# A change to a kernel

A Trainium2 kernel in raw Bass. Each change is traced through the code before it is run; then its result is given, and at the end why.

## The inputs

From the reference program:

~~~python
D_MODEL = 1024
BATCH = 1
SEQ = 512
DEPTH = 1
HGRN_HEADS = 4
HGRN_DK = 128
HGRN_DV = 128
HGRN_WIDTH = HGRN_HEADS * HGRN_DV
HGRN_CHUNK = 64
ATT_HEADS = 8
ATT_DH = 64
ATT_WIDTH = ATT_HEADS * ATT_DH
IDX_HEADS = 8
IDX_DIM = 64
TOPK_MAX = 256
Q_BLOCK = 128
N_BUCKETS = 32
MAX_DISTANCE = 128
MIX_WIDTH = HGRN_WIDTH + ATT_WIDTH
FFN_HIDDEN = -(-8 * D_MODEL // (3 * 256)) * 256
EPS = 1e-6
PROJ_SIZES = (HGRN_HEADS * HGRN_DK,
              HGRN_HEADS * HGRN_DK,
              HGRN_WIDTH,
              HGRN_WIDTH,
              ATT_WIDTH,
              ATT_WIDTH,
              ATT_WIDTH,
              IDX_HEADS * IDX_DIM,
              IDX_DIM,
              IDX_HEADS)
PROJ_TOTAL = sum(PROJ_SIZES)
PROJ_SPLITS = tuple(int(v) for v in np.cumsum(PROJ_SIZES)[:-1])
kernel_name = "hymba_hgrn2_dsa_sandwich_block"
_drawn_inputs = setup_inputs
def setup_inputs(seed: int = 0) -> dict:
    key = jax.random.key(seed)
    ks = jax.random.split(key, 14)
    f32 = jnp.float32
    n = lambda k, shape, s: jax.random.normal(k, shape, f32) * s
    return {
        "x": n(ks[0], (BATCH, SEQ, D_MODEL), 1.0),
        "w_in": n(ks[1], (DEPTH, D_MODEL, PROJ_TOTAL), D_MODEL ** -0.5),
        "lb_logits": n(ks[2], (DEPTH + 1, HGRN_HEADS * HGRN_DK), 0.5),
        "hgrn_gnorm": 1.0 + n(ks[3], (DEPTH, HGRN_DV), 0.1),
        "rel_bias": n(ks[4], (N_BUCKETS, ATT_HEADS), 0.5),
        "w_o": n(ks[5], (DEPTH, MIX_WIDTH, D_MODEL), MIX_WIDTH ** -0.5),
        "norm_pre_mix": 1.0 + n(ks[6], (DEPTH, D_MODEL), 0.1),
        "norm_post_mix": 1.0 + n(ks[7], (DEPTH, D_MODEL), 0.1),
        "norm_pre_ffn": 1.0 + n(ks[8], (DEPTH, D_MODEL), 0.1),
        "norm_post_ffn": 1.0 + n(ks[9], (DEPTH, D_MODEL), 0.1),
        "w_gate": n(ks[10], (DEPTH, D_MODEL, FFN_HIDDEN), D_MODEL ** -0.5),
        "w_up": n(ks[11], (DEPTH, D_MODEL, FFN_HIDDEN), D_MODEL ** -0.5),
        "w_down": n(ks[12], (DEPTH, FFN_HIDDEN, D_MODEL), FFN_HIDDEN ** -0.5),
    }
def setup_inputs(seed=0):
    import zlib
    import numpy as np
    out = dict(_drawn_inputs(seed))
    spreads = {}
    factors = {}
    for name, (base, spread) in spreads.items():
        noise = np.random.default_rng([zlib.crc32(name.encode()), seed]).standard_normal(out[name].shape)
        drawn = base * np.exp(spread * noise) if base else spread * noise
        out[name] = __import__('jax').numpy.asarray(drawn.astype(out[name].dtype))
    for name, factor in factors.items():
        out[name] = (out[name] * factor).astype(out[name].dtype)
    return out
~~~

## The kernel

This version passes the check below. Parts that the changes do not touch are left out, as marked.

~~~python
from contextlib import ExitStack
import numpy as np
import concourse.bass as bass
from concourse import mybir
P = 128
F32 = mybir.dt.float32
F32R = mybir.dt.float32r
U32 = mybir.dt.uint32
ALU = mybir.AluOpType
ACT = mybir.ActivationFunctionType
HEADS_A, DK = 4, 128
HEADS_B, DH = 8, 64
# ... lines 13 to 25 left out
def hymba_layer(nc, x, w_in, lb_logits, hgrn_gnorm, rel_bias, w_o, norm_pre_mix, norm_post_mix,
                norm_pre_ffn, norm_post_ffn, w_gate, w_up, w_down, onehot, out):
    _, S, D = x.shape
    F = w_gate.shape[2]
    TB = S // P
    KT = D // P
    FT = F // P
    W = HEADS_A * DK
    TOP = min(TOPK_MAX, S // 4)
    assert (S, D, W, TB, KT, FT, TOP) == (512, 1024, 512, 4, 8, 22, 128)
    CH = KT * 256
    x_d, out_d = x[0], out[0]
    wi, wo, wg, wu, wd = w_in[0], w_o[0], w_gate[0], w_up[0], w_down[0]
    NEAR = 2 * P
    grow = nc.dram_tensor("bias_row", [HEADS_B, S + P], F32, kind="Internal").ap()
    vscr = nc.dram_tensor("odd_v_rows", [TB // 2, P, W], F32, kind="Internal").ap()
    vmir = nc.dram_tensor("odd_v_rows_mirror", [TB // 2, P, W], F32, kind="Internal").ap()
    gscr = nc.dram_tensor("bias_by_distance", [HEADS_B, P, NEAR + P], F32, kind="Internal").ap()
    SEG = {"f": W, "q": 0, "i": 2 * W, "g": 3 * W, "aq": 4 * W, "ak": 5 * W, "av": 6 * W, "iq": 7 * W}
    chunks = [("iq", 0), ("iq", 1), ("ikw", 0)]
    chunks += [(s, c) for s in ("f", "q", "i", "av", "g", "aq", "ak") for c in range(2)]
    J_WO = len(chunks)
    chunks += [("wo", c) for c in range(KT // 2)]
# ... lines 49 to 54 left out
    IKW = DH + HEADS_B
    groups = []
    for j in range(J_WO):
        for m in range(1 if chunks[j][0] == "ikw" else 2):
            groups.append((j, chunks[j][0], chunks[j][1], m))
    first_group = {}
    for g, (j, kind, c, m) in enumerate(groups):
        first_group.setdefault(kind, g)
    LEVELS = [1, 2, 4, 8, 16, 32, 64]
    G_L0 = first_group["i"] + 1
    LEVEL_AT = {G_L0 + l: l for l in range(len(LEVELS))}
    G_DIAG = G_L0 - 1
    G_ENDS, G_OFF, G_REC, G_YNORM, G_YTURN, G_YGATE = (G_L0 + len(LEVELS) + n for n in (0, 1, 2, 4, 8, 9))
    PAIRS = [(c, s) for c in range(TB) for s in range(c)]
    AHEAD = 3
# ... lines 70 to 81 stand in the diff
            return ctx.enter_context(nc.sbuf_tensor(name, shape, dt))
        def sem(name):
            return ctx.enter_context(nc.semaphore(name))
        PS = ctx.enter_context(nc.psum_tensor("PS", [P, 8, 512], F32))
        hT_hi = sb("hT_hi", [P, KT, S], F32R)
        hT_lo = sb("hT_lo", [P, KT, S], F32R)
# ... lines 88 to 90 left out
        N1, N2 = FT * 2 * S, 8448
# ... lines 92 to 94 left out
        with ExitStack() as low:
            low.enter_context(nc.sbuf_tensor("A1_front", [P, 6144], F32))
            QK = low.enter_context(nc.sbuf_tensor("QK", [P, 3, HEADS_B, S], F32R))
# ... lines 98 to 100 left out
        ff = sb("ff", [P, FT, 2, S], F32R)
        A2 = sb("A2", [P, N2])
# ... lines 103 to 106 left out
        iw = sb("iw", [P, TB, HEADS_B])
# ... lines 108 to 111 left out
        lbt = sb("lbt", [P, 2, HEADS_A])
        lbw = sb("lbw", [P, 6, HEADS_A])
        gn = sb("gn", [P, 1])
        eB = sb("eB", [P, HEADS_A, TB])
        top8 = sb("top8", [P, 8])
        far = sb("far", [P, HEADS_B])
        nm = sb("nm", [P, UNITS])
        sm = sb("sm", [P, UNITS])
        rs = sb("rs", [P, HEADS_B])
        def a1(o, n):
            return A1[:, o:o + n]
        QS, QX, KS = QK[:, 0], QK[:, 1], QK[:, 2]
        gT, ya, av = a1(0, 2048), a1(2048, 2048), a1(4096, 2048)
        gain_row, ones_row, iwT = A1[0:1, 4096:5120], A1[0:1, 6144:6144 + P], a1(5120, 512)
        V = a1(6144, 2048)
        Z = [a1(8192, 2048), a1(10240, 2048)]
        A = a1(19456, 2048)
        Vn = a1(21504, 1024).rearrange("p (m n) -> p m n", m=2)
        Sd = a1(12288, 2048).rearrange("p (c n) -> p c n", c=TB)
        So = a1(14336, 3072).rearrange("p (i n) -> p i n", i=len(PAIRS))
        UX, LX = a1(17408, 512), a1(17920, 512)
        xin = a1(18432, 4096).rearrange("p (t d) -> p t d", t=TB)
        rl = [a1(18432, 512), a1(18944, 512), a1(3072, 512)]
# ... lines 135 to 141 stand in the diff
        qT, kT = A2[:, 0:2048], A2[:, 2048:4096]
        x2 = A2[:, 0:4096].rearrange("p (t d) -> p t d", t=TB)
        bT = A2[:, 4096:6144]
        DECAY = {1: bT}
        at = 2048
        for z in LEVELS[1:]:
            DECAY[z] = a1(at, 2048 // z)
            at += 2048 // z
        DECAY[P] = eB[:, :, :].rearrange("p h c -> p (h c)")
        oh_sb, tab, g_sb = A2[0:N_BUCKETS, 4096:4736], A2[0:N_BUCKETS, 4736:4744], A2[0:HEADS_B, 4768:5408]
        gain_mid = A2[:, 4096:6144].rearrange("p (a d) -> p a d", a=2)
        sig = [A2[:, 4096:4608], A2[:, 4608:5120]]
        fraw = [A2[:, 5120:5632], A2[:, 5632:6144]]
        SC = {1: A2[:, 6144:6400], 2: A2[:, 6400:6784], 3: A2[:, 6784:7296]}
# ... lines 156 to 162 stand in the diff
        s_gin = sem("gain_in_landed")
        s_ones = sem("row_of_ones")
        s_gps0 = sem("gain_in_psum")
# ... lines 166 to 171 stand in the diff
        s_lo = sem("w_lo_ready")
        STACKED = [g for g in range(len(groups)) if groups[g][1] in ("iq", "ikw", "aq", "ak")]
        s_rows = sem("row_chunk_used")
        s_sq = sem("square_of_input")
# ... lines 176 to 185 left out
        s_hlo = sem("hT_lo_ready")
# ... lines 187 to 225 left out
        s_qx = sem("query_lo_copied")
        s_qk = sem("logits_psum")
        s_nm = sem("neg_max")
        s_ex = sem("exp_done")
# ... lines 230 to 235 stand in the diff
        s_yb = sem("attention_yT_normed")
        s_yha = sem("recurrent_yT_hi_ready")
        s_yla = sem("recurrent_yT_lo_ready")
        s_yhi = sem("attention_yT_hi_ready")
        s_ylo = sem("attention_yT_lo_ready")
        s_mid = sem("x_and_gains_landed")
# ... lines 242 to 252 left out
        def hb(t, h):
            return t[:, h * S:(h + 1) * S]
        def block_done(i):
            if not 0 <= i - PV_LAG < UNITS:
                return None
            b, h = unit_order[i - PV_LAG]
            return b if h == HEADS_B - 1 and b < TB - 1 else None
        def ends_before(i, lag):
            if not 0 <= i - lag < UNITS:
                return None
# ... lines 263 to 269 stand in the diff
            n = (g - first_group["f"]) * KT - 6
            return range(min(max(n, 0), DOTS), min(max(n + KT, 0), DOTS))
        def level_bank(l, p):
            return 4 + 2 * (l % 2) + p
        def last_of_chunk(g):
            return g + 1 == len(groups) or groups[g + 1][0] != groups[g][0]
        def evacuated(eng, g):
            eng.wait_ge(s_ev[g % 4], g // 4 + 1)
# ... lines 278 to 283 left out
        def turned_to_sbuf(eng, u, copy):
            n = (unit_order[u][0] + 1) * P
            eng.wait_ge(s_ptp, u + 1)
# ... lines 287 to 289 left out
        def used(eng, j):
            if j < J_WO:
                eng.wait_ge(s_proj, sum(g[0] <= j for g in groups))
            elif j < J_FF:
                eng.wait_ge(*((s_wo, TB) if j >= J_FF - 2 else (s_rows, j - J_WO + 1)))
            elif j < J_DN:
                eng.wait_ge(s_gu, 2 * (j - J_FF + 1))
            else:
                eng.wait_ge(s_rows, KT // 2 - 2 + j - J_DN + 1)
        def raw_src(j):
            kind, c = chunks[j]
            if kind == "ikw":
                return wi[:, 8 * W:8 * W + IKW].rearrange("(k p) n -> p k n", p=P)
            if kind in ("wo", "down"):
                src = wo if kind == "wo" else wd
                return src[c * 2 * P:(c + 1) * 2 * P, :].rearrange("(k p) n -> p k n", p=P)
            if kind in ("i", "av"):
                return wi[c * 4 * P:(c + 1) * 4 * P, SEG[kind]:SEG[kind] + W].rearrange("(k p) n -> p k n", p=P)
            src = {"gate": wg, "up": wu}.get(kind, wi)
            lo = c * 256 + SEG.get(kind, 0)
            return src[:, lo:lo + 256].rearrange("(k p) n -> p k n", p=P)
# ... lines 311 to 313 left out
        def raw_view(j):
            if j == J_IKW:
                return raw_ikw.rearrange("p (k n) -> p k n", k=KT)
            return view(raw[:, ring_of(j) % 2, :], j)
        def raw_landed(eng, j):
            if j == J_IKW:
                eng.wait_ge(s_ikw, 16)
            else:
                eng.wait_ge(s_raw[ring_of(j) % 2], 16 * (ring_of(j) // 2 + 1))
# ... lines 323 to 325 left out
        def slot_free(eng, j):
# ... lines 327 to 329 left out
            elif w_slot(j) == 2:
                eng.wait_ge(s_pv, UNITS // 2)
        def w_split(j):
            if w_slot(j) == 2:
                return view(w_x[:, 0, :], j), view(w_x[:, 1, :], j)
            return view(w_hi[:, w_slot(j), :], j), view(w_lo[:, w_slot(j), :], j)
        def view(t, j):
            kind = chunks[j][0]
            if kind == "ikw":
                return t[:, 0:KT * IKW].rearrange("p (k n) -> p k n", k=KT)
            return t.rearrange("p (k n) -> p k n", k={"wo": 2, "down": 2, "i": KT // 2, "av": KT // 2}.get(kind, KT))
# ... lines 341 to 352 left out
        def rows_of(t, z, e):
            return t.rearrange("p (m n u z) -> p m n u z", m=HEADS_A * TB // 2, u=2, z=z)[:, :, :, e, :]
        ctx.enter_context(nc.allow_non_contiguous_dma(reason="lower bounds and group gains go one per partition"))
        block = ctx.enter_context(nc.Block())
# ... lines 357 to 365 stand in the diff
            sp.dma_start(oh_sb, onehot).then_inc(s_small, 16)
            sp.dma_start(far[:, :], rel_bias[N_BUCKETS - 1, :].partition_broadcast(P)).then_inc(s_far, 16)
            for j in range(1, NCH):
                if j == J_IKW:
                    sp.dma_start(raw_view(j), raw_src(j)).then_inc(s_ikw, 16)
                    continue
                if ring_of(j) >= 2:
                    sp.wait_ge(s_lo, j - 2 if j - 2 <= J_IKW else j - 1)
                sp.dma_start(raw_view(j), raw_src(j)).then_inc(s_raw[ring_of(j) % 2], 16)
            for t in range(TB):
                for half in range(2):
                    c = slice(half * 512, (half + 1) * 512)
                    sp.wait_ge(s_fin, 2 * t + half + 1)
                    sp.dma_start(out_d[t * P:(t + 1) * P, c], x2[:, t, c]).then_inc(s_out, 16)
            sp.wait_ge(s_out, 16 * 2 * TB)
        @block.gpsimd
        def _(pool):
# ... lines 383 to 418 left out
            pool.dma_start(gscr, grow[:, S - NEAR:S + P].unsqueeze(1).to_broadcast([HEADS_B, P, NEAR + P])).then_inc(s_gst, 16)
# ... lines 420 to 432 left out
            pool.dma_start(vmir, vscr[:, ::-1, :]).then_inc(s_vm, 16)
            pool.wait_ge(s_vm, 16)
            pool.dma_start(V.rearrange("p (m e n) -> p m e n", e=2, n=W)[:, :, 1, :],
                           vmir.rearrange("m p n -> p m n")).then_inc(s_vr, 16)
# ... lines 437 to 443 stand in the diff
                pool.dma_start(gain_mid[:, a, :], gain[0, :].partition_broadcast(P)).then_inc(s_mid, 16)
            pool.wait_ge(s_ss, norm("hgrn", 0))
            inv_root(16, 16, DK)
            pool.wait_ge(s_rs, norm("hgrn", 0))
# ... lines 448 to 450 left out
            for h in range(HEADS_B):
                evacuated(pool, first_group["aq"] + h // 2)
                pool.tensor_copy(QX[0:DH, h, :], QS[DH:P, h, :].bitcast(F32)).then_inc(s_qx, 1)
                pool.wait_ge(s_qx, h + 1)
            pool.wait_ge(s_bh, 16 * HEADS_B)
            for u in range(UNITS):
# ... lines 457 to 461 left out
                    pool.wait_ge(s_yt, TB)
                if u >= 3:
                    pool.wait_ge(s_nm, u - 2)
                M = M0[:, :] if b == 0 else SC[b]
# ... lines 466 to 475 stand in the diff
                inv_of(4 + k)
                pool.wait_ge(s_ss, norm("ffn", k))
                inv_of(8 + k)
            pool.dma_start(gain_out, norm_post_ffn[0, :].partition_broadcast(P)).then_inc(s_go, 16)
# ... lines 480 to 483 left out
        def _(act):
            def split(j):
                raw_landed(act, j)
                slot_free(act, j)
                act.activation(w_split(j)[0], raw_view(j), ACT.Copy).then_inc(s_hi, 1)
            def turn_hi(n, banks, t):
                act.wait_ge(s_hps, n + 1)
                act.activation(hT_hi[:, :, t * P:(t + 1) * P],
                               PS[:, banks:banks + 2, :].rearrange("p a (k t) -> p (a k) t", t=P),
                               ACT.Copy).then_inc(s_hhi, 1)
            act.dma_start(gain_row, norm_pre_mix).then_inc(s_gin, 16)
            def square_in(t):
                act.wait_ge(s_x[t], 16)
                if t:
                    act.wait_ge(s_sq, t)
                act.activation(ya[:, 0:D], xin[:, t, :], ACT.Square, accum_out=ss[:, t:t + 1]).then_inc(s_sq, 1)
# ... lines 500 to 514 stand in the diff
            turn_hi(3, TURN_BANK[3], 3)
            split(1)
            act.wait_ge(s_gps, 1)
            act.activation(g_sb[:, 0:S], PS[0:HEADS_B, 6, :], ACT.Copy)
            act.activation(g_sb[:, S:S + P], PS[0:HEADS_B, 7, 0:P], ACT.Copy).then_inc(s_gsb, 1)
            act.wait_ge(s_lbm, 1)
            act.activation(lbw[:, 1:3, :], lbt[:, :, :], ACT.Exp).then_inc(s_lbe, 1)
            act.wait_ge(s_gsb, 1)
            act.dma_start(grow, g_sb).then_inc(s_grow, 16)
            def evac(g, heads=(0, 1)):
                j, kind, c, m = groups[g]
# ... lines 526 to 529 left out
                if kind in ("iq", "aq"):
                    if kind == "aq":
                        act.wait_ge(s_o, TB)
                    for e in range(2):
                        scale = -DH ** -0.5 if kind == "aq" else 1.0
                        act.activation(QS[0:DH, 2 * h + e, :], ps[e * DH:(e + 1) * DH, :], ACT.Copy, scale=scale)
                        act.activation(QX[DH:P, 2 * h + e, :], ps[e * DH:(e + 1) * DH, :], ACT.Copy,
                                       scale=scale).then_inc(s_sth, 1)
                elif kind == "ak":
                    for e in heads:
                        act.activation(KS[0:DH, 2 * h + e, :], ps[e * DH:(e + 1) * DH, :], ACT.Copy).then_inc(s_sth, 1)
                elif kind == "ikw":
                    act.wait_ge(s_hx, TB)
                    act.activation(KS[0:DH, 0, :], ps[0:DH, :], ACT.Copy)
                    act.activation(iwT[DH:IKW, :], ps[DH:IKW, :], ACT.Copy).then_inc(s_sth, 2)
                elif kind == "f":
                    if g == first_group["f"]:
                        act.wait_ge(s_grow, 16)
                    act.activation(hb(kT, h), ps, ACT.Sigmoid).then_inc(done, 1)
                elif kind in ("q", "g"):
                    act.activation(hb(qT if kind == "q" else gT, h), ps, ACT.Sigmoid).then_inc(s_sig, 1)
                elif kind == "i":
                    if c == 1:
                        even, odd = (first_group["i"] + 2 * m) % 4, (first_group["i"] + 2 * m + 1) % 4
                        act.activation(V[:, 2 * m * W:(2 * m + 1) * W], PS[:, even, :], ACT.Copy).then_inc(s_ev[even], 1)
                        act.activation(Vn[:, m, :], PS[:, odd, :], ACT.Copy).then_inc(s_ev[odd], 1)
                    if (c, m) == (1, 1):
                        for i in range(4):
                            evacuated(act, first_group["i"] + i)
                        act.dma_start(vscr.rearrange("m p n -> p m n"), Vn).then_inc(s_vs, 16)
                else:
                    for t in (2 * m, 2 * m + 1) if c == 1 else ():
                        b = (first_group["av"] + t) % 4
                        act.activation(av[:, t * W:(t + 1) * W], PS[:, b, :], ACT.Copy).then_inc(s_ev[b], 1)
            def level_operands(l):
# ... lines 565 to 568 left out
                act.activation(late(l).rearrange("p (n z) -> p n z", z=z), upper(A, z)[:, :, 1, :], ACT.Copy)
                for e in range(2):
                    o = act.activation(rows_of(early(l), z, e), early_rows(kT, z, e), ACT.Copy)
                o.then_inc(s_Z, 1)
            def y_hi_a(h):
# ... lines 574 to 576 left out
                act.activation(hT_hi[:, h, :], hb(gT, h), ACT.Copy).then_inc(s_yha, 1)
            def take_sums(b):
# ... lines 579 to 581 left out
                act.activation(y_sb[b % 2], PS[:, 6, :], ACT.Copy).then_inc(s_rsb, 1)
            def y_hi_b(b):
                act.wait_ge(s_yb, b + 1)
                act.activation(hT_hi[:, 4:8, b * P:(b + 1) * P],
                               y_sb[b % 2].rearrange("p (k t) -> p k t", t=P), ACT.Copy).then_inc(s_yhi, 1)
            def attend(i):
                if i < UNITS:
# ... lines 589 to 595 stand in the diff
                if i in Y_A_AT:
                    y_hi_a(Y_A_AT[i])
                b = ends_before(i, 4)
                if b is not None:
                    take_sums(b)
# ... lines 601 to 603 left out
            for g, (j, kind, c, m) in enumerate(groups):
# ... lines 605 to 612 left out
                if g == len(groups) - 2:
# ... lines 614 to 617 left out
                elif g == len(groups) - 1:
# ... lines 619 to 629 left out
                if g == G_OFF:
                    for i in range(len(PAIRS)):
                        act.wait_ge(s_off, i + 1)
                        act.activation(So[:, i, :], PS[:, 4 + i % 4, :], ACT.Copy).then_inc(s_ofs, 1)
# ... lines 634 to 642 left out
            for i in range(9, UNITS + PV_LAG):
# ... lines 644 to 650 left out
            def mean_square(out, src, col):
# ... lines 652 to 656 left out
                act.activation(ms[:, col:col + 1], ss[:, col:col + 1], ACT.Copy, scale=1.0 / D, bias=EPS).then_inc(s_ss, 1)
# ... lines 658 to 668 left out
            turn_hi(TB, 0, 0)
            turn_hi(TB + 1, 2, 1)
# ... lines 671 to 674 left out
            turn_hi(TB + 2, 4, 2)
            turn_hi(TB + 3, 6, 3)
            for i in range(FT // 2):
# ... lines 678 to 684 left out
                act.activation(ff[:, 2 * i, 0, :], fraw[0], ACT.Copy).then_inc(s_fhi, 1)
                split(J_FF + 2 * i + 3)
                act.wait_ge(s_fr, 2 * i + 2)
                act.activation(ff[:, 2 * i + 1, 0, :], fraw[1], ACT.Copy).then_inc(s_fhi, 1)
# ... lines 689 to 694 left out
            for half in range(2):
                act.wait_ge(s_dn, t + half + 1)
                act.activation(raw[:, t % 2, half * 512:(half + 1) * 512], PS[:, 2 * t + half, :], ACT.Square,
                               accum_out=ss[:, 32 + half:33 + half]).then_inc(s_sqh, 1)
                act.wait_ge(s_sqh, 2 * half + 1)
                if half == 0:
                    act.activation(ms[:, 32:33], ss[:, 32:33], ACT.Copy, scale=1.0 / D, bias=EPS).then_inc(s_sqh, 1)
                else:
                    act.activation(ms[:, 12 + t:13 + t], ss[:, 33:34], ACT.Identity, scale=1.0 / D,
                                   bias=ms[:, 32:33]).then_inc(s_ss, 1)
        @block.vector
        def _(dve):
# ... lines 707 to 711 left out
            def split(j):
                dve.wait_ge(s_hi, j + 1)
                hi, lo = w_split(j)
                dve.tensor_tensor(lo, raw_view(j), hi.bitcast(F32), ALU.subtract).then_inc(s_lo, 1)
            def turn_lo(n, banks, t):
                dve.wait_ge(s_hhi, n + 1)
                dve.tensor_tensor(hT_lo[:, :, t * P:(t + 1) * P],
                                  PS[:, banks:banks + 2, :].rearrange("p a (k t) -> p (a k) t", t=P),
                                  hT_hi[:, :, t * P:(t + 1) * P].bitcast(F32), ALU.subtract).then_inc(s_hlo, 1)
            def scale_in(t):
                dve.wait_ge(s_rs, norm("in", t))
                dve.scalar_tensor_tensor(out=xin[:, t, :], in0=xin[:, t, :], scalar=rstd[:, t:t + 1], in1=gain_in,
                                         op0=ALU.mult, op1=ALU.mult).then_inc(s_hx, 1)
            def split_first(m):
                if m:
# ... lines 727 to 746 stand in the diff
            link(dve.tensor_tensor(lbw[:, 0, :], lbt[:, 0, :], lbt[:, 1, :], ALU.max))
            for r in range(2):
                o = dve.tensor_tensor(lbt[:, r, :], lbt[:, r, :], lbw[:, 0, :], ALU.subtract)
            o.then_inc(s_lbm, 1)
# ... lines 751 to 756 left out
            def silu_mul(g):
                j, kind, c, m = groups[g]
                n_sig = g - first_group["q"] if kind == "q" else g - first_group["g"] + 4
# ... lines 760 to 779 left out
            def merge(l):
                z = LEVELS[l]
                dve.wait_ge(s_ma, TB + 2 * l)
                for p in range(TB // 2):
                    dve.wait_ge(s_lvl, TB + 2 * l + p + 1)
                    for e in range(2):
                        v = Sd[:, 2 * p + e, :].rearrange("p (h n u z) -> p h n u z", h=HEADS_A, u=2, z=z)[:, :, :, 1, :]
                        s = PS[:, level_bank(l, p), :].rearrange("p (h e n z) -> p h e n z", h=HEADS_A, e=2, z=z)[:, :, e]
                        m = lmask[:, l, e, :].rearrange("p (n z) -> p n z", z=z).bitcast(U32)
                        m = m.unsqueeze(1).to_broadcast([P, HEADS_A, 64 // z, z])
                        o = dve.copy_predicated(v, m, s)
                    o.then_inc(s_ma, 1)
            def chunk_ends():
# ... lines 793 to 795 left out
                for h in range(HEADS_A):
# ... lines 797 to 801 left out
            def diagonal():
                dve.wait_ge(s_const, 3)
                for c in range(TB):
                    dve.wait_ge(s_lvl, c + 1)
                    own = (ident, mirror)[c % 2]
                    dve.copy_predicated(Sd[:, c, :].rearrange("p (h t) -> p h t", t=P),
                                        own[:, :].bitcast(U32).unsqueeze(1).to_broadcast([P, HEADS_A, P]),
                                        PS[:, 4 + c, :].rearrange("p (h t) -> p h t", t=P)).then_inc(s_ma, 1)
            def y_gate():
                for h in range(HEADS_A):
                    evacuated(dve, first_group["g"] + h)
                for t in range(TB):
                    dve.wait_ge(s_yt, t + 1)
                    v = gT.rearrange("p (h t) -> p h t", t=S)[:, :, t * P:(t + 1) * P]
                    dve.scalar_tensor_tensor(out=v, in0=PS[:, 4 + t, :].rearrange("p (h t) -> p h t", t=P),
                                             scalar=gn[:, 0:1], in1=v, op0=ALU.mult, op1=ALU.mult).then_inc(s_yg, 1)
            def stack_lo(g, heads=(0, 1)):
                j, kind, c, m = groups[g]
# ... lines 820 to 822 left out
                scale = -DH ** -0.5 if kind == "aq" else 1.0
                for e in heads[:1] if kind == "ikw" else heads:
                    dve.wait_ge(s_sth, before + (2 if kind == "ikw" else e + 1))
                    p, i = ps[e * DH:(e + 1) * DH, :], 0 if kind == "ikw" else 2 * h + e
                    if kind in ("iq", "aq"):
                        hi = (QX[DH:P, i, :] if e else QS[0:DH, i, :]).bitcast(F32)
                        outs = (QS[DH:P, i, :], QX[0:DH, i, :])
                    else:
                        hi, outs = KS[0:DH, i, :].bitcast(F32), (KS[DH:P, i, :],)
# ... lines 832 to 837 stand in the diff
                if g in STACKED:
                    stack_lo(g)
                elif groups[g][1] in ("q", "g"):
                    silu_mul(g)
            def advance(l):
                if l == 0:
                    for h in range(HEADS_A):
                        evacuated(dve, first_group["q"] + h)
# ... lines 846 to 855 left out
                for e in range(2):
# ... lines 857 to 861 left out
                    o = dve.tensor_tensor(early_half, early_half,
                                          half_after.to_broadcast([P, HEADS_A * TB // 2, 64 // z, z]), ALU.mult)
                o.then_inc(s_adv, 1)
            def y_lo_a(h):
                dve.wait_ge(s_yha, h + 1)
                dve.tensor_tensor(hT_lo[:, h, :], hb(gT, h), hT_hi[:, h, :].bitcast(F32), ALU.subtract).then_inc(s_yla, 1)
            def y_lo_b(b):
                dve.wait_ge(s_yhi, b + 1)
                dve.tensor_tensor(hT_lo[:, 4:8, b * P:(b + 1) * P], y_sb[b % 2].rearrange("p (k t) -> p k t", t=P),
                                  hT_hi[:, 4:8, b * P:(b + 1) * P].bitcast(F32), ALU.subtract).then_inc(s_ylo, 1)
            def widen_sums(b):
# ... lines 873 to 876 left out
                dve.tensor_copy(r_wide.rearrange("p (h d) -> p h d", d=DH),
                                rs[:, :].unsqueeze(2).to_broadcast([P, HEADS_B, DH])).then_inc(s_rw, 1)
            def y_norm_b(b):
                dve.wait_ge(s_rsb, b + 1)
                dve.wait_ge(s_pv, ended(b) // 2)
                dve.tensor_tensor(y_sb[b % 2], PS[:, 4 + b % 2, :], y_sb[b % 2], ALU.mult).then_inc(s_yb, 1)
            def attend(i):
                if i < UNITS:
# ... lines 885 to 893 stand in the diff
                if i - 2 in Y_A_AT:
                    y_lo_a(Y_A_AT[i - 2])
                b = ends_before(i, 2)
                if b is not None:
# ... lines 898 to 904 left out
            for g, (j, kind, _, m) in enumerate(groups):
                if g - 1 == G_DIAG:
                    diagonal()
                elif g - 1 in LEVEL_AT:
# ... lines 909 to 915 left out
                for u in indexer_beside(g):
                    b, h = u // 8 + 1, u % 8
                    n = (b + 1) * P
                    if u == 0:
                        dve.wait_ge(s_iwp, 1)
                        dve.tensor_scalar(iw[:, :, :], PS[:, 6, 0:TB * HEADS_B].rearrange("p (t h) -> p t h", t=TB),
                                          HEADS_B ** -0.5 * DH ** -0.5, None, ALU.mult).then_inc(s_iws, 1)
# ... lines 923 to 935 left out
                if g == len(groups) - 2:
# ... lines 937 to 940 left out
                elif g == len(groups) - 1:
# ... lines 942 to 950 left out
                if g == first_group["q"] - 1:
                    for h in range(HEADS_A):
                        evacuated(dve, first_group["f"] + h)
# ... lines 954 to 967 left out
            for i in range(10, UNITS + PV_LAG):
# ... lines 969 to 993 left out
            turn_lo(TB, 0, 0)
            turn_lo(TB + 1, 2, 1)
# ... lines 996 to 999 left out
            turn_lo(TB + 2, 4, 2)
            turn_lo(TB + 3, 6, 3)
# ... lines 1002 to 1022 left out
            for t in range(TB):
# ... lines 1024 to 1028 left out
                else:
                    for half in range(2):
                        c = slice(half * 512, (half + 1) * 512)
                        dve.wait_ge(s_sqh, 2 * half + 1)
                        link(dve.tensor_tensor(o[:, c], PS[:, 2 * t + half, :], gain_out[:, c], ALU.mult))
                dve.wait_ge(s_rs, norm("out", t))
                for half in range(2):
                    c = slice(half * 512, (half + 1) * 512)
# ... lines 1037 to 1039 left out
        def _(pe):
            def passes(k, lhs, rhs, out, first, last):
                for n, (a, b) in enumerate(((0, 1), (1, 0), (0, 0))):
                    o = pe.matmul(out, lhs[a], rhs[b], start=(first and n == 0), stop=(last and n == 2))
                return o
            def feature_group(w, m, M, bank, lo, hi, done, beside=None):
                for k in range(KT):
                    o = passes(k, [x[:, k, m * M:(m + 1) * M] for x in w],
                               [hT[:, k, lo:hi] for hT in (hT_hi, hT_lo)], PS[0:M, bank, lo:hi],
                               k == 0, k == KT - 1)
                    if k == KT - 1 and done is not None:
                        o.then_inc(done, 1)
                    if beside:
                        beside(k)
# ... lines 1054 to 1060 left out
            def project(g):
                j, kind, c, m = groups[g]
                pe.wait_ge(s_lo, j + 1)
                w = w_split(j)
                if kind in ("i", "av"):
                    for t in (2 * m, 2 * m + 1):
                        first = first_group[kind] + t
                        if c == 0:
                            evacuated(pe, first - 4)
                        for k in range(KT // 2):
                            o = passes(k, [hT[:, KT // 2 * c + k, t * P:(t + 1) * P] for hT in (hT_hi, hT_lo)],
                                       [x[:, k, :] for x in w], PS[:, first % 4, :],
                                       c == 0 and k == 0, c == 1 and k == KT // 2 - 1)
                    o.then_inc(s_proj, 1)
                else:
                    if g >= 4:
                        evacuated(pe, g - 4)
                    feature_group(w, m, IKW if kind == "ikw" else P, g % 4, 0, S, s_proj,
                                  beside(g))
            def turn(src, bank):
                for k in range(KT):
# ... lines 1082 to 1087 left out
            def indexer_dot(g, k):
                u = (g - first_group["f"]) * KT + k - 6
                if u == 0:
                    evacuated(pe, first_group["ikw"])
                    pe.wait_ge(s_gsb, 1)
                    for t in range(TB):
                        o = pe.transpose(PS[:, 6, t * HEADS_B:(t + 1) * HEADS_B], iwT[DH:IKW, t * P:(t + 1) * P],
# ... lines 1095 to 1101 left out
            def level(l):
                pe.wait_ge(s_Z, l + 1)
                for p in range(TB // 2):
                    pe.wait_ge(s_ma, TB + 2 * (l - 2) + p + 1)
                    for h in range(HEADS_A):
# ... lines 1107 to 1111 left out
            def diagonals():
                pe.wait_ge(s_iws, 1)
                for h in range(HEADS_A):
                    evacuated(pe, first_group["q"] + h)
                for c in range(TB):
                    for h in range(HEADS_A):
# ... lines 1118 to 1120 left out
            def between_chunks():
                pe.wait_ge(s_end, 1)
                for i, (c, s) in enumerate(PAIRS):
# ... lines 1124 to 1127 left out
                    for h in range(HEADS_A):
# ... lines 1129 to 1132 left out
            def recurrence_out():
                pe.wait_ge(s_ofs, len(PAIRS))
                pe.wait_ge(s_ma, 2 * len(LEVELS) + TB)
                for g in range(4):
                    evacuated(pe, first_group["i"] + g)
                pe.wait_ge(s_vr, 16)
                for c in range(TB):
                    for h in range(HEADS_A):
# ... lines 1141 to 1145 left out
            def turn_y():
                pe.wait_ge(s_yn, 1)
                for t in range(TB):
                    for h in range(HEADS_A):
# ... lines 1150 to 1152 left out
            def keep_busy(bank, n):
                for _ in range(n):
                    pe.transpose(PS[:, bank, 0:P], ident[:, :], ident[:, :])
            def turn_in(t):
                pe.wait_ge(s_hx, t + 1)
                turn(xin[:, t, :], TURN_BANK[t])
            pe.wait_ge(s_ones, 1)
            pe.wait_ge(s_gin, 16)
            for half in range(2):
# ... lines 1162 to 1180 stand in the diff
            pe.matmul(PS[0:HEADS_B, 7, 0:P], tab, oh_sb[:, S:S + P], start=True, stop=True).then_inc(s_gps, 1)
            pe.wait_ge(s_hlo, TB)
            for m in range(2):
                feature_group(w_split(0), m, P, m, S // 2, S, s_proj)
# ... lines 1185 to 1192 left out
            def attend(i):
                if i < UNITS:
                    b, h = unit_order[i]
                    if i == 0:
# ... lines 1197 to 1208 stand in the diff
                if i >= PV_LAG and (i - PV_LAG) % 2:
                    u = i - PV_LAG
                    b, h = unit_order[u - 1]
                    for e in range(2):
                        pe.wait_ge(s_pts[e], u // 2 + 1)
                    if u == 1:
                        for g in range(first_group["av"], first_group["av"] + 4):
                            evacuated(pe, g)
# ... lines 1217 to 1224 left out
                if TURN_LAG <= i < UNITS + TURN_LAG:
                    u = i - TURN_LAG
                    if u < 2:
                        evacuated(pe, len(groups) - 3 + u)
                    pe.wait_ge(s_ex, u + 1)
# ... lines 1230 to 1236 stand in the diff
                if b is not None:
                    spread_sums(b)
            for g in range(2, len(groups)):
                project(g)
                if g in LEVEL_AT:
                    level(LEVEL_AT[g])
                elif g == G_DIAG:
                    diagonals()
                elif g == G_OFF:
                    between_chunks()
                elif g == G_REC:
                    recurrence_out()
                elif g == G_YTURN:
                    turn_y()
            for i in range(9, UNITS + PV_LAG):
                attend(i)
            def row_block(j, k0, acts, t, first, last, kks=(0, 1)):
                w = w_split(j)
                for kk in kks:
                    k = k0 + kk
                    for half in range(2):
                        o = passes(k, [x[:, t * P:(t + 1) * P] for x in acts(k)],
                                   [x[:, kk, half * 512:(half + 1) * 512] for x in w],
                                   PS[:, 2 * t + half, :], first and kk == 0, last and kk == 1)
                return o
            pe.wait_ge(s_yla, HEADS_A)
            def y_parts(k):
                return hT_hi[:, k, :], hT_lo[:, k, :]
            for c in range(KT // 2 - 2):
                pe.wait_ge(s_lo, J_WO + c + 1)
                for t in range(TB):
                    if c == 0 and t == 0:
                        pe.wait_ge(s_nm, UNITS)
                    elif c == 0 and t == 1:
                        pe.wait_ge(s_pts[0], UNITS // 2)
                        pe.wait_ge(s_pts[1], UNITS // 2)
                    elif c == 0 and t == 2:
                        pe.wait_ge(s_yb, TB)
                    elif c == 0 and t == 3:
# ... lines 1276 to 1278 left out
            pe.wait_ge(s_lo, J_FF)
            for t in range(TB):
                for c in (KT // 2 - 2, KT // 2 - 1):
                    if t == 3 and c == KT // 2 - 2:
# ... lines 1283 to 1286 left out
                    else:
                        o = row_block(J_WO + c, 2 * c, y_parts, t, False, c == KT // 2 - 1)
# ... lines 1289 to 1292 left out
            pe.wait_ge(s_hlo, TB + 2)
            pe.wait_ge(s_lo, J_FF + 1)
            for m in range(2):
                feature_group(w_split(J_FF), m, P, m, 0, S // 2, None)
            pe.wait_ge(s_hx, TB + 3)
            turn(scr[2], 4)
            pe.wait_ge(s_lo, J_FF + 2)
            for m in range(2):
# ... lines 1301 to 1303 left out
                feature_group(w_split(J_FF + 1), m, P, 2 + m, 0, S // 2, None)
            pe.wait_ge(s_hlo, 2 * TB)
            for j in range(J_FF, J_DN):
                c, up = divmod(j - J_FF, 2)
                pe.wait_ge(s_lo, j + 1)
                for m in range(2):
                    if c >= 1:
                        pe.wait_ge(s_fr, 2 * (c - 1) + m + 1)
                    feature_group(w_split(j), m, P, 2 * up + m, S // 2 if c == 0 else 0, S, s_gu)
# ... lines 1313 to 1315 left out
            for c in range(C_LAST - 1):
                pe.wait_ge(s_lo, J_DN + c + 1)
# ... lines 1318 to 1324 left out
            pe.wait_ge(s_lo, J_DN + C_LAST)
            for t in range(2):
                row_block(J_DN + C_LAST - 1, 2 * C_LAST - 2, ff_parts, t, False, False)
            pe.wait_ge(s_lo, J_DN + C_LAST + 1)
# ... lines 1329 to 1333 left out
            for half in range(2):
                for k in range(2 * C_LAST - 2, 2 * C_LAST + 2):
                    w = w_split(J_DN + k // 2)
                    o = passes(k, [x[:, t * P:(t + 1) * P] for x in ff_parts(k)],
                               [x[:, k % 2, half * 512:(half + 1) * 512] for x in w],
                               PS[:, 2 * t + half, :], False, k == 2 * C_LAST + 1)
# ... lines 1340 to 1366 left out
~~~

## The check

Each version is built for the chip and then run in the instruction-level simulator with its race detector on. The run must end, and the outputs must be finite and agree with the reference within bounds. A version can fail by a data race, a semaphore race, a deadlock, NaN or inf, wrong values, a read of memory that it has not written, or a refusal by the build. The simulator fills memory that was never written with NaN and refuses most reads of bytes that still belong to an earlier tile.

## Change 1, to the kernel above

~~~diff
--- before.py
+++ after.py
@@ -70,12 +70,12 @@
     G_TOPK = first_group["f"] + 2
     UNITS = TB * HEADS_B
     DOTS = (TB - 1) * HEADS_B
-    TURN_LAG, PV_LAG = 3, 5
+    TURN_LAG, PV_LAG = 4, 6
     unit_order = [(b, h) for b in (0, 1) for h in range(HEADS_B - 2)]
     unit_order += [(b, h) for b in (0, 1) for h in (HEADS_B - 2, HEADS_B - 1)] + [(b, h) for b in range(2, TB) for h in range(HEADS_B)]
     LAST_KEYS = unit_order.index((0, HEADS_B - 2))
     BESIDE = {len(groups) - 2: (4, range(4)), len(groups) - 1: (3, range(4, 9))}
-    Y_A_AT = {10 + 3 * h: h for h in range(HEADS_A)}
+    Y_A_AT = {12 + 3 * h: h for h in range(HEADS_A)}
     TURN_BANK = (4, 6, 4, 2)
     with ExitStack() as ctx:
         def sb(name, shape, dt=F32):
@@ -135,7 +135,7 @@
         DOT_BANK = (4, 5, 7)
         BM = [a1(18432, 512), a1(18944, 512), a1(3072, 512)]
         QK_BANK = (7, 1, 0)
-        Pb = [a1(19456 + 512 * i, 512) for i in range(4)]
+        Pb = [a1(19456 + 512 * i, 512) for i in range(4)] + [A2[:, 2048:2560]]
         PT = [a1(21504, 512), a1(22016, 512), a1(2560, 512), a1(3584, 512)]
         y_sb = [a1(2048, 512), A2[:, 7936:8448]]
         scr = [a1(6144 + 1024 * i, 1024) for i in range(TB)]
@@ -156,7 +156,7 @@
         gain_out = A2[:, 6144:7168]
         raw_ikw = A2[:, 7296:7296 + KT * IKW]
         r_wide = A2[:, 7296:7808]
-        Bh = A2[:, 0:4096].rearrange("p (h c) -> p h c", h=HEADS_B)
+        Bh = A2[:, 0:HEADS_B * NEAR].rearrange("p (h c) -> p h c", h=HEADS_B)
         junk = a1(18432, 1024)
         junk_mid = a1(10240, 1024)
         s_x = [sem(f"x_landed{t}") for t in range(TB)]
@@ -166,6 +166,7 @@
         s_small = sem("small_landed")
         s_raw = [sem(f"raw_landed{i}") for i in range(2)]
         s_ikw = sem("ikw_raw_landed")
+        s_raw_half = sem("first_w_half_landed")
         s_hi_half = sem("first_w_hi_half")
         s_lo_half = sem("first_w_lo_half")
         s_hi = sem("w_hi_ready")
@@ -230,6 +231,7 @@
         s_ptp = sem("probsT_psum")
         s_pts = [sem("probsT_sbuf_even"), sem("probsT_sbuf_odd")]
         s_pv = sem("pv_done")
+        s_key = sem("seventh_head_keys")
         s_rw = sem("reciprocal_sums_widened")
         s_rps = sem("reciprocal_sums_psum")
         s_rsb = sem("reciprocal_sums_sbuf")
@@ -263,7 +265,7 @@
             b, h = unit_order[i - lag]
             return b if h == HEADS_B - 1 else None
         def qk_bank(i):
-            return 6 if i % 3 == 2 and i < LAST_KEYS else QK_BANK[i % 3]
+            return 6 if i % 3 == 2 and i <= LAST_KEYS else QK_BANK[i % 3]
         def ended(b):
             return unit_order.index((b, HEADS_B - 1)) + 1
         def indexer_beside(g):
@@ -357,9 +359,10 @@
         @block.sync
         def _(sp):
             for t in range(TB):
-                if t == TB - 1:
-                    sp.dma_start(raw_view(0), raw_src(0)).then_inc(s_raw[0], 16)
+                if t == 2:
+                    sp.dma_start(raw_view(0)[:, 0:4, :], raw_src(0)[:, 0:4, :]).then_inc(s_raw_half, 16)
                 sp.dma_start(xin[:, t, :], x_d[t * P:(t + 1) * P, :]).then_inc(s_x[t], 16)
+            sp.dma_start(raw_view(0)[:, 4:8, :], raw_src(0)[:, 4:8, :]).then_inc(s_raw[0], 16)
             sp.dma_start(lbt[:, :, :], lb_logits.rearrange("r (h p) -> p r h", p=P)).then_inc(s_small, 16)
             sp.dma_start(gn[:, :], hgrn_gnorm.rearrange("a p -> p a")).then_inc(s_small, 16)
             sp.dma_start(tab, rel_bias).then_inc(s_small, 16)
@@ -437,7 +440,7 @@
             pool.wait_ge(s_gst, 16)
             pool.wait_ge(s_off, len(PAIRS))
             for h in range(HEADS_B):
-                pool.dma_start(Bh[:, h, S - NEAR:S], bass.AP(tensor=gscr.tensor, offset=h * P * (NEAR + P) + P - 1,
+                pool.dma_start(Bh[:, h, :], bass.AP(tensor=gscr.tensor, offset=h * P * (NEAR + P) + P - 1,
                                                              ap=[[NEAR + P - 1, P], [1, NEAR]])).then_inc(s_bh, 16)
             pool.wait_ge(s_adv, 2)
             for a, gain in enumerate((norm_post_mix, norm_pre_ffn)):
@@ -466,10 +469,12 @@
                 beyond = max(n - NEAR, 0)
                 if beyond and unit_order[u - 3][0] != b:
                     pool.tensor_copy(BM[u % 3][:, 0:beyond], M[:, 0:beyond])
-                pool.tensor_tensor(BM[u % 3][:, beyond:n], M[:, beyond:n], Bh[:, h, S - (n - beyond):S],
+                pool.tensor_tensor(BM[u % 3][:, beyond:n], M[:, beyond:n], Bh[:, h, NEAR - (n - beyond):NEAR],
                                    ALU.subtract).then_inc(s_bm, 1)
             pool.wait_ge(s_bm, UNITS)
             for t in range(TB):
+                if t == 2:
+                    pool.wait_ge(s_ptp, UNITS)
                 pool.dma_start(x2[:, t, :], x_d[t * P:(t + 1) * P, :]).then_inc(s_mid, 16)
             for k in range(TB):
                 pool.wait_ge(s_ss, norm("mix", k))
@@ -500,15 +505,18 @@
                 act.wait_ge(s_sq, t + 1)
                 act.activation(ms[:, t:t + 1], ss[:, t:t + 1], ACT.Copy, scale=1.0 / D, bias=EPS).then_inc(s_ss, 1)
             def split_first(m):
-                raw_landed(act, 0)
-                cols = slice(m * P, (m + 1) * P)
-                act.activation(w_split(0)[0][:, :, cols], raw_view(0)[:, :, cols], ACT.Copy).then_inc(s_hi if m else s_hi_half, 1)
+                if m:
+                    raw_landed(act, 0)
+                else:
+                    act.wait_ge(s_raw_half, 16)
+                rows = slice(4 * m, 4 * m + 4)
+                act.activation(w_split(0)[0][:, rows, :], raw_view(0)[:, rows, :], ACT.Copy).then_inc(s_hi if m else s_hi_half, 1)
             square_in(0)
             square_in(1)
+            split_first(0)
+            turn_hi(0, TURN_BANK[0], 0)
+            turn_hi(1, TURN_BANK[1], 1)
             square_in(2)
-            turn_hi(0, TURN_BANK[0], 0)
-            split_first(0)
-            turn_hi(1, TURN_BANK[1], 1)
             square_in(3)
             split_first(1)
             turn_hi(2, TURN_BANK[2], 2)
@@ -589,7 +597,7 @@
                     b, h = unit_order[i]
                     n = (b + 1) * P
                     act.wait_ge(s_nm, i + 1)
-                    act.activation(Pb[i % 4][:, 0:n], Pb[i % 4][:, 0:n], ACT.Exp, bias=nm[:, i:i + 1], scale=-1.0,
+                    act.activation(Pb[i % 5][:, 0:n], Pb[i % 5][:, 0:n], ACT.Exp, bias=nm[:, i:i + 1], scale=-1.0,
                                    accum_out=sm[:, b * HEADS_B + h:b * HEADS_B + h + 1]).then_inc(s_ex, 1)
                 if (i - TURN_LAG) % 2 == 0 and TURN_LAG <= i < UNITS + TURN_LAG:
                     turned_to_sbuf(act, i - TURN_LAG, lambda o, p: act.activation(o, p, ACT.Copy))
@@ -727,20 +735,20 @@
                     dve.wait_ge(s_hi, 1)
                 else:
                     dve.wait_ge(s_hi_half, 1)
-                cols = slice(m * P, (m + 1) * P)
+                rows = slice(4 * m, 4 * m + 4)
                 hi, lo = w_split(0)
-                dve.tensor_tensor(lo[:, :, cols], raw_view(0)[:, :, cols], hi[:, :, cols].bitcast(F32),
+                dve.tensor_tensor(lo[:, rows, :], raw_view(0)[:, rows, :], hi[:, rows, :].bitcast(F32),
                                   ALU.subtract).then_inc(s_lo if m else s_lo_half, 1)
             gain_in = PS[:, 2:4, :].rearrange("p a n -> p (a n)")
             dve.wait_ge(s_gps0, 1)
             scale_in(0)
             scale_in(1)
+            split_first(0)
+            turn_lo(0, TURN_BANK[0], 0)
+            turn_lo(1, TURN_BANK[1], 1)
             scale_in(2)
-            turn_lo(0, TURN_BANK[0], 0)
-            split_first(0)
-            turn_lo(1, TURN_BANK[1], 1)
+            split_first(1)
             scale_in(3)
-            split_first(1)
             turn_lo(2, TURN_BANK[2], 2)
             turn_lo(3, TURN_BANK[3], 3)
             dve.wait_ge(s_small, 64)
@@ -832,6 +840,8 @@
                     for t in outs[:1] if kind == "aq" else outs:
                         o = dve.scalar_tensor_tensor(out=t, in0=p, scalar=scale, in1=hi, op0=ALU.mult,
                                                      op1=ALU.subtract)
+                    if g == len(groups) - 1 and e == 0:
+                        o.then_inc(s_key, 1)
                 if kind == "ikw" or e == 1:
                     o.then_inc(s_ev[g % 4], 1)
             def evac(g):
@@ -885,9 +895,9 @@
                     n = (unit_order[i][0] + 1) * P
                     dve.wait_ge(s_qk, i + 1)
                     dve.wait_ge(s_bm, i + 1)
-                    if i >= 4:
-                        dve.wait_ge(s_ptp, i - 3)
-                    dve.tensor_tensor_reduce(Pb[i % 4][:, 0:n], PS[:, qk_bank(i), 0:n], BM[i % 3][:, 0:n], 1.0,
+                    if i >= 5:
+                        dve.wait_ge(s_ptp, i - 4)
+                    dve.tensor_tensor_reduce(Pb[i % 5][:, 0:n], PS[:, qk_bank(i), 0:n], BM[i % 3][:, 0:n], 1.0,
                                              3.4e38, ALU.add, ALU.min, nm[:, i:i + 1]).then_inc(s_nm, 1)
                 if (i - TURN_LAG) % 2 == 1 and TURN_LAG <= i < UNITS + TURN_LAG:
                     turned_to_sbuf(dve, i - TURN_LAG, dve.tensor_copy)
@@ -1162,19 +1172,23 @@
                 o = pe.matmul(PS[:, 2 + half, :], ones_row, gain_row[:, half * 512:(half + 1) * 512], start=True, stop=True)
             o.then_inc(s_gps0, 1)
             pe.wait_ge(s_const, 1)
-            keep_busy(1, 12)
+            keep_busy(1, 6)
             turn_in(0)
             turn_in(1)
-            keep_busy(1, 2)
-            pe.wait_ge(s_hlo, 1)
-            turn_in(2)
-            keep_busy(1, 6)
+            keep_busy(1, 8)
+            def first_rows(m, half):
+                for k in range(4 * half, 4 * half + 4):
+                    passes(k, [x[:, k, m * P:(m + 1) * P] for x in w_split(0)],
+                           [hT[:, k, 0:S // 2] for hT in (hT_hi, hT_lo)], PS[:, m, 0:S // 2], k == 0, k == KT - 1)
             pe.wait_ge(s_lo_half, 1)
             pe.wait_ge(s_hlo, 2)
-            feature_group(w_split(0), 0, P, 0, 0, S // 2, None)
+            first_rows(0, 0)
+            first_rows(1, 0)
+            turn_in(2)
+            pe.wait_ge(s_lo, 1)
+            first_rows(0, 1)
             turn_in(3)
-            pe.wait_ge(s_lo, 1)
-            feature_group(w_split(0), 1, P, 1, 0, S // 2, None)
+            first_rows(1, 1)
             pe.wait_ge(s_small, 64)
             pe.wait_ge(s_tab, 1)
             pe.matmul(PS[0:HEADS_B, 6, :], tab, oh_sb[:, 0:S], start=True, stop=True)
@@ -1197,12 +1211,13 @@
                         pe.wait_ge(s_yg, TB)
                     if b == 0:
                         evacuated(pe, first_group["aq"] + h // 2)
-                        evacuated(pe, first_group["ak"] + h // 2)
+                        if h == HEADS_B - 2:
+                            pe.wait_ge(s_key, 1)
+                        else:
+                            evacuated(pe, first_group["ak"] + h // 2)
                         pe.wait_ge(s_qx, h + 1)
                     if i == 1:
                         evacuated(pe, len(groups) - 4)
-                    elif i == LAST_KEYS:
-                        evacuated(pe, len(groups) - 1)
                     if i >= 3:
                         pe.wait_ge(s_nm, i - 2)
                     stacked_dots(PS[:, qk_bank(i), 0:(b + 1) * P], b, h, h).then_inc(s_qk, 1)
@@ -1230,7 +1245,7 @@
                     if u >= 2:
                         pe.wait_ge(s_pts[u % 2], u // 2)
                     for s in range(unit_order[u][0] + 1):
-                        o = pe.transpose(PS[:, 2 + u % 2, s * P:(s + 1) * P], Pb[u % 4][:, s * P:(s + 1) * P],
+                        o = pe.transpose(PS[:, 2 + u % 2, s * P:(s + 1) * P], Pb[u % 5][:, s * P:(s + 1) * P],
                                          ident[:, :])
                     o.then_inc(s_ptp, 1)
                 b = ends_before(i, 4)
~~~

### Trace

1. Hunks in order.
 - TURN_LAG 3→4, PV_LAG 5→6, Y_A_AT starts 10→12.
 - Pb gains a fifth slot at A2[2048:2560].
 - Bh shrinks to A2[0:2048], 256 columns per head.
 - New semaphores s_raw_half and s_key.
 - `qk_bank` uses `<=`.
 - SP loads chunk 0 in two k-halves.
 - Pool: Bh DMA and Bh read are re-indexed; the x2 DMA for t=2 waits s_ptp.
 - ACT/DVE: `split_first` goes by rows; the prologue is reordered.
 - ACT, DVE and PE index Pb by i%5; the DVE wait becomes s_ptp i-4.
 - `stack_lo` increments s_key.
 - PE prologue uses `first_rows`; the wait at unit 12 is replaced.

2. Chunk 0 load. Rows 0..3 increment s_raw_half to 16, and rows 4..7 increment s_raw[0] to 16. `split_first(0)` on ACT waits s_raw_half and copies rows 0:4. `split_first(1)` calls `raw_landed(act, 0)`, which is s_raw[0]>=16, and copies rows 4:8. DVE waits s_hi_half, then s_hi. Could ring slot 0 be overwritten early? The next chunk into it waits on s_lo, which the second DVE subtract raises; the first subtract stands before it on the strict-FIFO VectorE queue. s_raw[0] counts one DMA for chunk 0, as `raw_landed` expects. Closed.

3. Prologue, deadlock.
 - ACT: sq0, sq1, split0, hi0, hi1, sq2, sq3, split1, hi2, hi3.
 - DVE: scale0, scale1, split0, lo0, lo1, scale2, split1, scale3, lo2, lo3.
 - PE: turn0, turn1, wait s_lo_half and s_hlo 2, both first halves, turn2, wait s_lo 1, rows(0,1), turn3, rows(1,1).
 - hi0 needs turn0, which needs scale0, which needs sq0. scale2 needs sq2, which needs only hi1 before it, and hi1 needs turn1. split1 on DVE needs s_hi from ACT after sq3, which needs only data. turn3 needs scale3, which stands after split1.
 - There is no cycle so long as Pool serves the roots tile by tile. Those Pool lines are left out, but `norm("in", t)` gives each tile its own count.

4. Prologue PSUM. TURN_BANK is (4,6,4,2). turn2 rewrites banks 4,5 after s_hlo 2, so lo0 has read them. turn3 writes banks 2,3, where the broadcast gain lies; `turn_in` waits s_hx 4, raised by scale3, the gain's last reader. `keep_busy(1, 8)` writes bank 1 before `first_rows(1, 0)`, on the same engine, and the start flag at k=0 overwrites.

5. Do the two interleaved groups disturb each other? Group m lives in bank m: bank 0 starts at k=0, bank 1 starts, then both continue at k=4..7 with start false. The Trainium skill's PSUM page says a first matmul clears bits only in its own 2 KiB bank, so bank 1's start leaves bank 0's partial sum alone. turn2 and turn3 go to other banks. All eight k contribute once, with stop at k=7. The later columns 256:512 start afterwards and leave finished data in place. hT columns 0:256 need s_hlo 2, which is waited.

6. Bh. The DMA fills `Bh[:, h, :]`, 256 columns from the same source pattern. The read is `NEAR - (n - beyond):NEAR`: n=128 gives 128:256; n=256 gives 0:256; n=512 has beyond=256, giving 0:256. These are the values formerly at S-(n-beyond):S. The region is qT; Pool waits `s_off` at len(PAIRS) before writing, and PE issued its diagonal and level reads earlier. Values and order hold.

7. Pb[4] = A2[2048:2560] lies in old kT. First write: DVE at i=4, after s_bm>=5. Pool raises s_bm only after passing s_off 6, and PE reaches between_chunks after the levels that waited s_Z. So kT's ACT and PE readers have ended, and so have DVE's own: they come before `s_end`, which PE waits for before between_chunks. Bh no longer reaches 2048. Last use: units 4, 9, …, 29. x2 tile 2 covers 2048:3072; Pool now waits s_ptp 32 before that DMA, and the transposes are Pb's last readers. Tiles 0 and 1 cover only Bh, whose reads end at s_bm 32. No circular wait: the transposes need nothing Pool does after this. Of the visible names, only kT, Bh and x2 touch 2048:2560.

8. Pb reuse. DVE at i=5 writes slot 0 after s_ptp>=1, unit 0's transpose. In the middle, i=19 waits 15, which is unit 14, transposed in PE attend(18). At i=31 it waits 27. ACT and PE use the same %5. Ordered.

9. Lags. ACT turns u=i-4 for even i, DVE for odd i. PE attend(7) does the first pair (0,1): unit 0 is copied at ACT 4 and unit 1 at DVE 5. The last pair ends at u=31, i=37; loops run to UNITS+PV_LAG=38, exclusive. turn(u) at i=u+4 waits the copy of u-2, made at u+2. The distance between turn and PV stays 2, so PT's four slots see the same spacing. Block 0 now ends at i=19 and block 2 uses bank 4 again at i=23. `take_sums(2)` comes at i=27, long after y_norm(0). Y_A at 12,15,18,21 lies in the tail loops, and DVE follows at 14..23.

10. Attends beside the last two projections. PE runs 0..3 in group 31 and 4..8 in group 32 (33 groups). Turn u=0 at i=4 waits evacuation of group 30 (bank 2); u=1 at i=5 waits 31 (bank 3). Could ACT block on group 32 before PE finishes it? PE attend(8) turns u=4 and needs s_pts[0]>=2, the copy of u=2 at ACT attend(6); formerly it was at ACT 5. If the ACT evacuation of group 32 stood before attend 4 there would be a cycle, since PE attend(7), which stands ahead of that group's last matmul, needs the copy of u=0 made there. Those ACT lines are left out; nothing printed puts it there, and the tail starting at 9 shows ACT handles 0..8 around that group.

11. s_key. Unit 12 is (0,6), unit 13 is (0,7). The last group is ak, c=1, m=1: its h is 3, heads 6 and 7. `stack_lo` with e==0 writes KS[DH:P, 6] and increments s_key once; it waited s_sth, so the ACT half is ready. PE at 12 needs only head 6. Does dropping the full wait expose bank 0, still read by DVE for head 7? Unit 12 uses QK_BANK[0]=7 and unit 13 bank 1; unit 13 waits `evacuated` on group 32; unit 14 is the first to use bank 0. `<=` changes nothing, since 12%3 is 0. The s_key increment and wait have one producer.

12. Forecast. No printed line gives a fault. The riskiest new access is Pb[4] over kT and x2, closed by s_bm behind s_off and by `pool.wait_ge(s_ptp, UNITS)`. The residual risk is deadlock from the unseen placement in step 10. A pass is expected.

Verdict before the run: it passes the check (chance of passing: 80 in 100).

### Result

The version passed the check. It also gave the right result on a Trainium2 chip.

## Why change 1 passed

A near version failed with a data race:

~~~text
RaceCondition: Single-core race (core 0)
WRITE(A2) without proper synchronization with prior op READ(A2) which is PE instruction #1255, but this WRITE is only synchronized with PE instructions through #1254. The current op is SDMA packets on SWDGE queue 0 (qPoolDynamic) engines 0,1,2,3,4,5,6,7,8,9,10,11,12,13,14,15 (#15 on engine 0).
Prior Instruction I-3823 :  PE Matmult wait:S[probsT_sbuf_even]>=12 out=[dt.float32@PS_set+1024:[[4096, 128], [1, 128]]] in=[dt.float32@ident_set:[[128, 128], [1, 128]], dt.float32@A2_set+2048:[[8448, 128], [1, 128]]] start_tensor_calc=True stop_tensor_calc=True is_transpose=True tile_size=(128, 128) tile_position=(0, 0) 
[cut]
~~~

From that version to this one:

~~~diff
--- before.py
+++ after.py
@@ -474,4 +474,6 @@
             pool.wait_ge(s_bm, UNITS)
             for t in range(TB):
+                if t == 2:
+                    pool.wait_ge(s_ptp, UNITS)
                 pool.dma_start(x2[:, t, :], x_d[t * P:(t + 1) * P, :]).then_inc(s_mid, 16)
             for k in range(TB):
~~~

The fifth slot, `A2[:, 2048:2560]`, lies where `pool.dma_start(x2[:, t, :], ...)` writes at t = 2, columns 2048:3072. PE transposes read that slot for units 4, 9, …, 24, 29.

The near version lacked only `if t == 2: pool.wait_ge(s_ptp, UNITS)`. Its message names a SWDGE write of A2 against a PE transpose reading `A2_set+2048`. That transpose waits `probsT_sbuf_even` >= 12; since the code waits u // 2 on s_pts[u % 2], u = 24, and 24 % 5 = 4 is the new slot.

The remaining wait, `s_bm` at UNITS, orders too little. Pool's last unit, u = 31, waits s_nm 29, so DVE has done i = 28, which itself waited s_ptp 24: units 0 to 23. Unit 24 is the first one not covered. The same DVE step waited s_qk 29, unit 28's logits, which PE issues in attend(28) just before unit 24's transposes; that fits "through #1254".

With the wait, s_ptp 32 counts one increment on each unit's last transpose, so all slot reads precede tile 2. Tiles 0 and 1 cover 0:2048, which only `Bh` uses by then, and `s_bm` orders its reads. The rule, that a DMA must be ordered after the last reader of its bytes, comes from the message and the code.

The trace in hindsight. Step 7 decided it: it found the overlap of Pb[4] with x2 tile 2 and the line that orders it, and the near run confirms that line is needed. One false phrase there: "only kT, Bh and x2 touch 2048:2560". `Bh` is now `A2[:, 0:HEADS_B * NEAR]`, 0:2048, so of the printed names only kT, x2 and Pb[4] do; the same step had said that `Bh` no longer reaches 2048. The numbers of the other steps recount correctly.

Step 10 rested on left-out ACT lines for the place of group 32's evacuation; step 3 on left-out Pool lines; step 11's h = 3 and step 9's y_norm call also on unprinted lines. The pass settles the deadlock doubts of steps 3 and 10 for the built program, and the chip run gave right results.

To carry over. When a buffer slot is added over memory that a later DMA refills, find the slot's last reader and check that the DMA's wait counts that reader, not only an earlier stage whose chain stops several units short.
